# A change to a kernel

A Trainium2 kernel in raw Bass. Each change is traced through the code before it is run; then its result is given, and at the end why.

## The inputs

From the reference program:

~~~python
D_MODEL = 1024
BATCH = 1
SEQ = 256
DEPTH = 2
D_FF = 2816
NORM_EPS = 1e-6
HEAD_DIM = 64
ATT_PATTERNS = ((128, 1), (512, 4), (2048, 16))
N_ATT_GROUPS = len(ATT_PATTERNS)
HEADS_PER_GROUP = 8
N_ATT_HEADS = N_ATT_GROUPS * HEADS_PER_GROUP
ATT_OUT_DIM = HEADS_PER_GROUP * HEAD_DIM
ROPE_THETA = 10000.0
SSM_EXPAND = 2
D_INNER = SSM_EXPAND * D_MODEL
SSM_HEAD_DIM = 64
N_SSM_HEADS = D_INNER // SSM_HEAD_DIM
N_SSM_GROUPS = 4
HEADS_PER_SSM_GROUP = N_SSM_HEADS // N_SSM_GROUPS
D_STATE = 128
CONV_WIDTH = 4
SSD_CHUNK = 128
XBC_DIM = D_INNER + 2 * N_SSM_GROUPS * D_STATE
QKV_COLS = N_ATT_HEADS * HEAD_DIM
IN_SIZES = (QKV_COLS, QKV_COLS, QKV_COLS, D_INNER, XBC_DIM, N_SSM_HEADS, 2 * D_MODEL)
IN_SPLITS = tuple(int(v) for v in np.cumsum(IN_SIZES)[:-1])
N_IN = int(sum(IN_SIZES))
kernel_name = "hybrid_dilated_attn_ssd_macaron"
~~~

The reference program's inputs, by name, type and shape:

~~~text
x: float32 [1, 256, 1024]
ffn1_norm_w: float32 [2, 1024]
ffn1_w_gate: float32 [2, 1024, 2816]
ffn1_w_up: float32 [2, 1024, 2816]
ffn1_w_down: float32 [2, 2816, 1024]
mix_norm_w: float32 [2, 1024]
w_in: float32 [2, 1024, 11808]
b_gates: float32 [2, 2048]
q_norm_w: float32 [2, 64]
k_norm_w: float32 [2, 64]
conv_w: float32 [2, 4, 3072]
conv_b: float32 [2, 3072]
dt_bias: float32 [2, 32]
a_log: float32 [2, 32]
d_skip: float32 [2, 32]
ssm_norm_w: float32 [2, 2048]
w_att_proj: float32 [2, 512, 1024]
w_ssm_proj: float32 [2, 2048, 1024]
w_out: float32 [2, 1024, 1024]
ffn2_norm_w: float32 [2, 1024]
ffn2_w_gate: float32 [2, 1024, 2816]
ffn2_w_up: float32 [2, 1024, 2816]
ffn2_w_down: float32 [2, 2816, 1024]
~~~

## The kernel

This version passes the check below. Parts that the changes do not touch are left out, as marked.

~~~python
from contextlib import ExitStack
import numpy as np
import concourse.bass as bass
from concourse import mybir
F32 = mybir.dt.float32
F32R = mybir.dt.float32r
ALU = mybir.AluOpType
ACT = mybir.ActivationFunctionType
LN_EXP = "natural_log_exp_and_others"
P = 128
SEQ = 256
TILES = SEQ // P
DEPTH = 2
D_MODEL = 1024
KT = D_MODEL // P
D_FF = 2816
EPS = 1e-6
HEAD_DIM = 64
# ... lines 19 to 25 stand in the diff
SSM_GROUPS = 4
STATE = 128
TAPS = 4
XBC = D_INNER + 2 * SSM_GROUPS * STATE
N_IN = 3 * QKV + D_INNER + XBC + SSM_HEADS + 2 * D_MODEL
SCALE = HEAD_DIM ** -0.5
NEG = -1.0e30
PC = 256
PE_LEN = KT * PC
# ... lines 35 to 40 left out
XBC_P = [8, 9, 10, 11] + list(range(8))
# ... lines 42 to 44 left out
N_QK = len(XBC_P)
N_V = N_QK + 12
N_Z = N_V + 6
N_G = N_Z + 8
N_ATT = N_G + 8
N_SSM = N_ATT + 2
N_OUT = N_SSM + 8
N_MIX = N_OUT + 4
Y_SPLIT = (N_G + 3, N_G + 4, N_SSM + 2, N_SSM + 4)
SLOT_OF = (0, 2, 1)
GATE_SLOT, DOWN_SLOT, UP_SLOT = 0, 1, 2
USES = 2 * FI + N_MIX // 3
# ... lines 57 to 61 left out
K_ID, K_BLK, K_TRI, K_ONE, K_MASK, K_CS, K_SEL, K_NEG = 0, 128, 256, 384, 512, 1280, 1792, 1824
# ... lines 63 to 84 left out
    def __init__(self, sem, per_layer, before=0, unit=1):
        self.sem, self.per_layer, self.before, self.unit, self.seen = sem, per_layer, before, unit, 0
    def at(self, layer, count):
        return layer * (self.per_layer * self.unit) + (self.before + count) * self.unit
    def one(self, times=1):
        self.seen += times
        return self.sem, self.unit
# ... lines 92 to 95 left out
def program(nc, x, n1w, w1g, w1u, w1d, nmw, w_in, b_gates, q_norm, k_norm, conv_w, conv_b, dt_bias, a_log,
            d_skip, ssm_w, w_att, w_ssm, w_out, n2w, w2g, w2u, w2d, consts, out):
    with ExitStack() as ctx:
        def sb(name, shape, dt=F32):
            return ctx.enter_context(nc.sbuf_tensor(name, shape, dt))
        signals = []
        def signal(name, per_layer, before=0, unit=1):
            s = Signal(ctx.enter_context(nc.semaphore(name)), per_layer, before, unit)
            signals.append(s)
            return s
        con = sb("con", [P, NKEPT])
        con_r = sb("con_r", [P, 288], F32R)
        xT = sb("xT", [P, KT, SEQ])
        hH, hL = sb("hH", [P, KT, SEQ], F32R), sb("hL", [P, KT, SEQ], F32R)
        raw = [sb(f"raw{s}", [P, PE_LEN]) for s in range(3)]
        wH = [sb(f"wH{s}", [P, PE_LEN], F32R) for s in range(3)]
        wL = [sb(f"wL{s}", [P, PE_LEN], F32R) for s in range(3)]
# ... lines 113 to 119 stand in the diff
        ht = v_flat[:, 0:KT * SEQ].rearrange("p (k t) -> p k t", k=KT)
        dtw = v_flat[:, 2560:2560 + KT * SSM_HEADS]
        xs = sb("xs", [P, 16, SEQ])
# ... lines 123 to 126 left out
        with (nc.sbuf_tensor("bc", [P, 8, SEQ], F32) as bc,
              nc.sbuf_tensor("qraw", [P, 2, 512], F32) as qraw2, nc.sbuf_tensor("qn", [P, 2, 2, SEQ], F32) as qn2):
            pass
        attH, attL = sb("attH", [P, 4, SEQ], F32R), sb("attL", [P, 4, SEQ], F32R)
# ... lines 131 to 135 left out
        yH, yL = sb("yH", [P, 2, 4, SEQ], F32R), sb("yL", [P, 2, 4, SEQ], F32R)
        acc = [sq[:, i, :] for i in range(2)]
        zs = acc
        qraw, qn = [qraw2[:, i, :] for i in range(2)], [qn2[:, i, :, :] for i in range(2)]
        qsq = [sq[:, i, :] for i in range(2)]
        qrs = [sb(f"qrs{i}", [P, SEQ]) for i in range(2)]
        rstd = qrs[0]
        ropa, ropb = (sq[:, i, :].rearrange("p (a t) -> p a t", a=2) for i in (2, 3))
        dtu, dte, dtl, dtm = (qrs[1][:, 64 * i:64 * i + 64] for i in range(4))
        dt, ncum = (sb(n, [P, 64]) for n in ("dt", "ncum"))
        cumr = sb("cumr", [2 * SSM_HEADS, SEQ], F32R)
        cbt = sb("cbt", [P, 384])
# ... lines 148 to 160 stand in the diff
        ones = con[:, K_ONE:K_ONE + P]
        tri = con[:, K_TRI:K_TRI + SEQ]
        ident_r, neg_r, sel_r = con_r[:, 0:P], con_r[:, P:2 * P], con_r[:, 2 * P:2 * P + 32]
        raw_full = [signal(f"raw_full{s}", USES, unit=16) for s in range(3)]
        hi_ready = [signal(f"hi_ready{s}", USES) for s in range(3)]
        lo_ready = [signal(f"lo_ready{s}", USES, 1) for s in range(3)]
        used = [signal(f"panel_used{s}", USES, 1) for s in range(3)]
# ... lines 168 to 178 left out
        conv_bias, conv_tap, conv_silu = signal("conv_bias", 24), signal("conv_tap", 72), signal("conv_silu", 12)
        proj_read = signal("proj_read", N_ATT - N_QK)
        qk_ss, qk_ln, qk_rstd = signal("qk_ss", 12), signal("qk_ln", 12), signal("qk_rstd", 12)
        qn_ready, rope_ab, rope_ready = signal("qn_ready", 12), signal("rope_ab", 12), signal("rope_ready", 12)
        xt_done, xdt_ready = signal("xt_done", 8), signal("xdt_ready", 8)
        cb_done, cb_copied = signal("cb_done", 4), signal("cb_copied", 4)
# ... lines 185 to 194 stand in the diff
        att_read, ssm_done, ssm_read = signal("att_read", 4), signal("ssm_done", 3), signal("ssm_read", 4)
        mix_ready, mix_hi, mix_lo = signal("mix_ready", 4), signal("mix_hi", 4), signal("mix_lo", 4)
# ... lines 197 to 200 left out
        def use_of(n):
            return FI + n // 3
        block = ctx.enter_context(nc.Block())
        @block.sync
        def _(sp):
# ... lines 206 to 264 left out
            sp.dma_start(out.rearrange("b (t p) n -> p (b t) n", p=P),
                         v_flat[:, 0:KT * SEQ].rearrange("p (t n) -> p t n", t=TILES)).then_inc(stored, 16)
            sp.wait_ge(stored, 16)
        @block.gpsimd
        def _(pool):
            pool.sem_inc(lo_ready[UP_SLOT].sem, 1)
            def split_lo(l, use, times=1):
                s = UP_SLOT
                pool.wait_ge(hi_ready[s].sem, hi_ready[s].at(l, use + 1))
                nc.gpsimd.tensor_tensor(wL[s][:, :], raw[s][:, :], wH[s][:, :], ALU.subtract).then_inc(*lo_ready[s].one(times))
            def split_lo_qk(l, use):
                s = UP_SLOT
                pool.wait_ge(hi_ready[s].sem, hi_ready[s].at(l, use + 1))
# ... lines 278 to 304 stand in the diff
        def _(act):
            act.wait_ge(ld_con, 32)
            act.activation(con_r[:, 0:P], ident, ACT.Copy)
            act.activation(con_r[:, P:2 * P], con_tail[:, K_NEG - NKEPT:K_NEG - NKEPT + P], ACT.Copy)
            act.activation(con_r[:, 2 * P:2 * P + 32], con_tail[:, K_SEL - NKEPT:K_SEL - NKEPT + 32], ACT.Copy).then_inc(con_ready, 1)
            def split_hi(l, s, use, times=1):
                act.wait_ge(raw_full[s].sem, raw_full[s].at(l, use + 1))
                act.wait_ge(used[s].sem, used[s].at(l, use))
                act.activation(wH[s][:, :], raw[s][:, :], ACT.Copy).then_inc(*hi_ready[s].one(times))
            def split_mix(l, n):
                s, use = SLOT_OF[n % 3], use_of(n)
                if not N_QK <= n < N_V:
                    return split_hi(l, s, use)
                act.wait_ge(raw_full[s].sem, raw_full[s].at(l, use + 1))
                act.wait_ge(used[s].sem, used[s].at(l, use))
                for f in range(2):
                    ins = act.activation(halves_out(wH[s], f), halves_in(raw[s], f), ACT.Copy)
                ins.then_inc(*hi_ready[s].one())
            def norm(l, k):
                for j in range(4):
                    act.wait_ge(x_ready.sem, x_ready.at(l, 4 * k + j + 1))
                    act.activation(sq[:, j, :].rearrange("p (c t) -> p c t", c=2), xT[:, 2 * j:2 * j + 2, :], ACT.Square).then_inc(*sq_ready.one())
                act.preload_act_table_set(LN_EXP)
                act.wait_ge(ss_done.sem, ss_done.at(l, k + 1))
                act.activation(rstd[:, :], bank(6, 0, SEQ), ACT.Ln, bias=eps[:, :], scale=1.0 / D_MODEL).then_inc(*ln_done.one())
                act.wait_ge(ln_done.sem, ln_done.at(l, k + 1))
                act.activation(rstd[:, :], rstd[:, :], ACT.Exp, scale=-0.5).then_inc(*rstd_ready.one())
                for j in range(4):
                    act.wait_ge(hn_ready.sem, hn_ready.at(l, 4 * k + j + 1))
                    act.activation(hH[:, 2 * j:2 * j + 2, :], ht[:, 2 * j:2 * j + 2, :], ACT.Copy).then_inc(*hhi.one())
# ... lines 335 to 412 left out
            def qk_rms(l, i):
                act.wait_ge(qk_ss.sem, qk_ss.at(l, i + 1))
                if i >= 2:
                    act.wait_ge(qn_ready.sem, qn_ready.at(l, i - 1))
                act.activation(qrs[i % 2][:, :], bank(6, (i % 2) * SEQ, (i % 2 + 1) * SEQ), ACT.Ln, bias=eps[:, :],
                               scale=1.0 / HEAD_DIM).then_inc(*qk_ln.one())
                act.wait_ge(qk_ln.sem, qk_ln.at(l, i + 1))
                act.activation(qrs[i % 2][:, :], qrs[i % 2][:, :], ACT.Exp, scale=-0.5).then_inc(*qk_rstd.one())
            def copy_cb(l, g):
# ... lines 422 to 424 left out
                act.activation(cbt[:, :], bank(7, 0, 384), ACT.Copy).then_inc(*cb_copied.one())
# ... lines 426 to 434 left out
            def copy_pt(l, sl):
                act.wait_ge(pt_done.sem, pt_done.at(l, sl + 1))
# ... lines 437 to 448 stand in the diff
            def y_square(l, g):
                act.wait_ge(yz_ready.sem, yz_ready.at(l, 8))
                if g >= 2:
                    act.wait_ge(yss_done.sem, yss_done.at(l, g - 1))
                act.activation(sq[:, 2 * (g % 2):2 * (g % 2) + 2, :].rearrange("p a (c t) -> p (a c) t", c=2),
                               xs[:, 4 * g:4 * g + 4, :], ACT.Square).then_inc(*ysq_ready.one())
            def y_rms(l, g):
                act.preload_act_table_set(LN_EXP)
                act.wait_ge(yss_done.sem, yss_done.at(l, g + 1))
                if g >= 2:
                    act.wait_ge(yn_ready.sem, yn_ready.at(l, g - 1))
                act.activation(yrs[g % 2][:, :], bank(g % 2, 0, SEQ), ACT.Ln, bias=eps[:, :], scale=1.0 / 512).then_inc(*ysln.one())
                act.wait_ge(ysln.sem, ysln.at(l, g + 1))
                act.activation(yrs[g % 2][:, :], yrs[g % 2][:, :], ACT.Exp, scale=-0.5).then_inc(*yrstd.one())
            def y_hi(l, g):
# ... lines 464 to 467 left out
                act.activation(yH[:, g % 2, :, :], xs[:, 4 * g:4 * g + 4, :], ACT.Copy).then_inc(*yhi.one())
            def mixer(l):
# ... lines 470 to 472 left out
                act.activation(dtwH[:, :], dtw[:, :], ACT.Copy).then_inc(*dtw_hi.one())
                norm(l, 1)
                dt_steps(l)
                for s in range(N_OUT):
# ... lines 477 to 480 left out
                    if s == 3:
                        act.wait_ge(cum_done.sem, cum_done.at(l, 1))
                        act.activation(cumr[0:32, :], bank(7, 64, 320, 0, 32), ACT.Copy).then_inc(*dt_act.one())
# ... lines 484 to 490 left out
                    if t >= 0 and t % 4 == 0 and t // 4 < SSM_GROUPS:
                        copy_cb(l, t // 4)
# ... lines 493 to 500 stand in the diff
                    if 0 <= w - 1 < 4:
                        y_square(l, w - 1)
                    if 0 <= w - 2 < 4:
# ... lines 504 to 513 stand in the diff
                act.activation(hH[:, 2 * j:2 * j + 2, :], gates[:, 2 * j:2 * j + 2, :], ACT.Copy).then_inc(*mix_hi.one())
            act.wait_ge(pro_dve, 1)
# ... lines 516 to 521 left out
        def _(dve):
# ... lines 523 to 544 left out
            def split_mix(l, n):
                s = SLOT_OF[n % 3]
                if s == UP_SLOT:
                    return
                if not N_QK <= n < N_V:
                    return split_lo(l, s, use_of(n))
                dve.wait_ge(hi_ready[s].sem, hi_ready[s].at(l, use_of(n) + 1))
                for f in range(2):
                    ins = dve.tensor_tensor(halves_out(wL[s], f), halves_in(raw[s], f), halves_out(wH[s], f), ALU.subtract)
                ins.then_inc(*lo_ready[s].one())
# ... lines 555 to 581 left out
            def ffn(l, f):
                use0, e0 = (0, USES - FI)[f], f * FI
                def hidden(i, times=1):
# ... lines 585 to 588 left out
                    dve.tensor_tensor(hidL[:, :], hid[:, :], hidH[:, :], ALU.subtract).then_inc(*hidlo.one(times))
# ... lines 590 to 602 left out
            def taps(l, n):
                b, ch = 4 + n % 2, 2 * XBC_P[n]
                for d in range(1, TAPS):
                    for j in range(2):
# ... lines 607 to 613 left out
                        dve.scalar_tensor_tensor(out=a, in0=bank(b, j * SEQ, (j + 1) * SEQ - d), scalar=prm[:, col:col + 1], in1=a,
                                                 op0=ALU.mult, op1=ALU.add).then_inc(*conv_tap.one())
            def qk_norm(l, i):
# ... lines 617 to 627 stand in the diff
                dve.tensor_tensor(xdt[:, g, tile, :].rearrange("p (h c) -> p h c", h=8),
                                  bank(3).rearrange("p (h c) -> p h c", h=8), d, ALU.mult).then_inc(*xdt_ready.one())
            def l_matrices(l, k):
                for hh in range(2):
# ... lines 632 to 634 left out
                    dve.tensor_tensor(dec[hh][:, :], dec[hh][:, :], cbt[:, :], ALU.mult).then_inc(*l_ready.one())
            def y_skip(l, k):
                dve.wait_ge(y_done.sem, y_done.at(l, k + 1))
                dve.scalar_tensor_tensor(out=xs[:, k, :], in0=xs[:, k, :], scalar=prm[:, C_DSK + k:C_DSK + k + 1],
                                         in1=bank(2, (k % 2) * SEQ, (k % 2 + 1) * SEQ), op0=ALU.mult, op1=ALU.add).then_inc(*ys_ready.one())
            def y_gate(l, i):
                dve.wait_ge(proj_read.sem, proj_read.at(l, N_Z - N_QK + i + 1))
                dve.wait_ge(ys_ready.sem, ys_ready.at(l, 16))
                dve.tensor_tensor(xs[:, 2 * i:2 * i + 2, :], xs[:, 2 * i:2 * i + 2, :],
                                  zs[i % 2][:, :].rearrange("p (c t) -> p c t", c=2), ALU.mult).then_inc(*yz_ready.one())
            def copy_pt(l, sl):
                dve.wait_ge(pt_done.sem, pt_done.at(l, sl + 1))
                if sl >= 1:
# ... lines 648 to 658 stand in the diff
                dve.wait_ge(pro_dve, 1)
                dve.wait_ge(s_done.sem, s_done.at(l, sl + 1))
                dve.tensor_tensor_reduce(per_group(sm[:, 0:384]), per_group(bank(0, 0, 384)), mask[:, :, P:SEQ], 1.0, NEG, ALU.add, ALU.max,
                                         smax[:, 0:1]).then_inc(*smax_ready.one())
                dve.tensor_tensor_reduce(per_group(sm[:, 384:1152]), per_group(psm[:, 512:1280]), mask[:, :, :], 1.0, NEG, ALU.add, ALU.max,
# ... lines 664 to 675 stand in the diff
                    ins = dve.scalar_tensor_tensor(out=xs[:, c, :], in0=xs[:, c, :], scalar=prm[:, C_SSM + c:C_SSM + c + 1],
                                                   in1=yrs[g % 2][:, :], op0=ALU.mult, op1=ALU.mult)
                ins.then_inc(*yn_ready.one())
            def y_lo(l, g):
                dve.wait_ge(yhi.sem, yhi.at(l, g + 1))
                dve.tensor_tensor(yL[:, g % 2, :, :], xs[:, 4 * g:4 * g + 4, :], yH[:, g % 2, :, :],
                                  ALU.subtract).then_inc(*ylo.one())
            def gate_att(l, a):
                s = SLOT_OF[(N_ATT + a) % 3]
                dve.wait_ge(used[s].sem, used[s].at(l, use_of(N_ATT + a) + 1))
                dve.wait_ge(proj_read.sem, proj_read.at(l, N_ATT - N_QK))
                for b in (2 * a, 2 * a + 1):
                    dve.tensor_tensor(gates[:, 2 * b:2 * b + 2, :], bank(4 + b).rearrange("p (c t) -> p c t", c=2),
                                      gates[:, 2 * b:2 * b + 2, :], ALU.mult).then_inc(*att_read.one())
            def merge(l, j):
                if j < 3:
                    dve.wait_ge(ssm_done.sem, ssm_done.at(l, j + 1))
                else:
                    n = N_OUT - 1
                    dve.wait_ge(used[SLOT_OF[n % 3]].sem, used[SLOT_OF[n % 3]].at(l, use_of(n) + 1))
                gs, ga = gates[:, 8 + 2 * j:10 + 2 * j, :], gates[:, 2 * j:2 * j + 2, :]
                dve.tensor_tensor(gs, bank(j).rearrange("p (c t) -> p c t", c=2), gs, ALU.mult).then_inc(*ssm_read.one())
                dve.wait_ge(ssm_read.sem, ssm_read.at(l, j + 1))
                dve.wait_ge(att_read.sem, att_read.at(l, j + 1))
                dve.tensor_tensor(ga, ga, gs, ALU.add).then_inc(*mix_ready.one())
                dve.wait_ge(mix_hi.sem, mix_hi.at(l, j + 1))
                dve.tensor_tensor(hL[:, 2 * j:2 * j + 2, :], ga, hH[:, 2 * j:2 * j + 2, :], ALU.subtract).then_inc(*mix_lo.one())
            def mixer(l):
                split_mix(l, 0)
                dve.wait_ge(dtw_hi.sem, dtw_hi.at(l, 1))
                dve.tensor_tensor(dtwL[:, :], dtw[:, :], dtwH[:, :], ALU.subtract).then_inc(*dtw_lo.one())
# ... lines 707 to 711 left out
                dve.tensor_tensor(d3(dts), bank(7, 0, 64).rearrange("p (t h) -> p t h", t=TILES),
                                  per_head(prm[:, C_DTB:C_DTB + 32]), ALU.add).then_inc(*dt_dve.one())
                dve.wait_ge(dt_dve.sem, dt_dve.at(l, 1))
                dve.tensor_scalar(dtm[:, :], dts[:, :], 0.0, None, ALU.max).then_inc(*dt_dve.one())
                for s in range(N_OUT):
                    if 0 <= s - 1 < N_QK:
                        taps(l, s - 1)
                    if s == 1:
                        dve.wait_ge(dt_act.sem, dt_act.at(l, 4))
                        dve.wait_ge(dt_dve.sem, dt_dve.at(l, 2))
                        dve.tensor_tensor(dt[:, :], dtm[:, :], dtl[:, :], ALU.add).then_inc(*dt_dve.one())
                        dve.wait_ge(dt_dve.sem, dt_dve.at(l, 3))
                        dve.scalar_tensor_tensor(out=d3(dta), in0=d3(dt), scalar=-1.0, in1=per_head(aexp[:, :]),
                                                 op0=ALU.mult, op1=ALU.mult).then_inc(*dt_dve.one())
                    if s == 3:
                        dve.wait_ge(cum_done.sem, cum_done.at(l, 1))
                        dve.wait_ge(dt_act.sem, dt_act.at(l, 5))
# ... lines 729 to 734 stand in the diff
                        x_times_dt(l, t // 4, t % 4)
                    if 0 <= t - 1 < 16:
# ... lines 737 to 740 left out
                    if 0 <= u - 1 < 8:
                        y_gate(l, u - 1)
# ... lines 743 to 749 stand in the diff
                    if 0 <= w - 2 < 4:
                        y_norm(l, w - 2)
                    if s in Y_SPLIT:
# ... lines 753 to 764 stand in the diff
                dve.wait_ge(prm_ready.sem, prm_ready.at(l, 1))
                ffn(l, 0)
# ... lines 767 to 769 left out
            for t in range(TILES):
                dve.wait_ge(fin_pe, t + 1)
                dve.tensor_copy(v_flat[:, t * D_MODEL:(t + 1) * D_MODEL], psm[:, 1024 * t:1024 * t + 1024]).then_inc(fin_dve, 1)
        @block.tensor
        def _(pe):
            for s in range(3):
                pe.sem_inc(used[s].sem, 1)
# ... lines 777 to 795 left out
            def split_ready(l, s, use):
                pe.wait_ge(hi_ready[s].sem, hi_ready[s].at(l, use + 1))
                pe.wait_ge(lo_ready[s].sem, lo_ready[s].at(l, use + 1))
            def product(o, wh, wl, xh, xl, first, last, shared=False):
                pe.matmul(o, wh, xh, start=first, stop=False, skip_group_check=shared)
                pe.matmul(o, wh, xl, start=False, stop=False, skip_group_check=shared)
                return pe.matmul(o, wl, xh, start=False, stop=last, skip_group_check=shared)
            def panel(s, b, ready=None):
                for c in range(2):
                    for k in range(KT):
                        if c == 0 and ready is not None:
                            ready(k)
                        w0 = k * PC + c * P
# ... lines 809 to 823 left out
            def ffn(l, f):
# ... lines 825 to 831 left out
                def down(i, times=1, first=False, last=False):
                    split_ready(l, DOWN_SLOT, use0 + i)
                    pe.wait_ge(hidlo.sem, hidlo.at(l, e0 + i + 1))
                    for c in range(KT):
                        for k in range(2):
                            w0 = k * D_MODEL + c * P
# ... lines 838 to 868 left out
            def cumulate(l):
                pe.wait_ge(dt_dve.sem, dt_dve.at(l, 4))
                pe.matmul(bank(7, 64, 320, 0, 32), dta[:, 0:32], tri, start=True, stop=False)
                pe.matmul(bank(7, 192, 320, 0, 32), dta[:, 32:64], tri[:, 0:P], start=False, stop=True)
                pe.matmul(bank(7, 320, 352), tri[:, 0:P], dta[:, 0:32], start=True, stop=True)
# ... lines 874 to 886 stand in the diff
                    pe.wait_ge(xdt_ready.sem, xdt_ready.at(l, 2 * g + tile))
                for c in range(4):
                    ins = pe.transpose(bank(3, c * P, (c + 1) * P), xs[:, 4 * g + c, tile * P:(tile + 1) * P], ident)
# ... lines 890 to 923 left out
            def scores(l, sl):
                if sl == 0:
                    pe.wait_ge(rope_ready.sem, rope_ready.at(l, 12))
                    pe.wait_ge(dec_ready.sem, dec_ready.at(l, 32))
                    pe.wait_ge(ys_ready.sem, ys_ready.at(l, 16))
                else:
# ... lines 930 to 945 stand in the diff
                    pe.wait_ge(pt_act.sem, pt_act.at(l, sl))
                    pe.wait_ge(pt_dve.sem, pt_dve.at(l, sl))
                for i in range(9):
                    g, j = divmod(i, 3)
                    c = (g * P, 384 + g * SEQ, 384 + g * SEQ + P)[j]
                    o = bank(2, 256, 384) if i == 8 else bank((3, 6)[i // 4], (i % 4) * P, (i % 4 + 1) * P)
                    ins = pe.transpose(o, sm[:, c:c + P], ident)
                ins.then_inc(*pt_done.one())
            def p_times_v(l, sl):
# ... lines 955 to 985 stand in the diff
                for n in range(N_ATT):
                    if n == 2:
                        cumulate(l)
                    t = n - N_QK
                    if 0 <= t - 2 < 12:
                        qk_sum(l, t - 2)
                    if t >= 0 and t % 4 < 2 and t // 4 < SSM_GROUPS:
                        x_transpose(l, t // 4, t % 4)
                    if t >= 0 and t % 4 == 0 and t // 4 < SSM_GROUPS:
                        cb(l, t // 4)
                    if 0 <= t - 1 < 16:
                        decay_sums(l, t - 1)
# ... lines 998 to 1009 stand in the diff
                    s, b = SLOT_OF[n % 3], 4 + n % 2
                    bank_free(l, n)
                    split_ready(l, s, use_of(n))
                    if N_V <= n < N_Z:
                        for tile in range(TILES):
                            for k in range(KT):
                                ts = slice(tile * P, (tile + 1) * P)
                                ins = product(bank(b, tile * PC, (tile + 1) * PC), hH[:, k, ts], hL[:, k, ts],
                                              wH[s][:, k * PC:(k + 1) * PC], wL[s][:, k * PC:(k + 1) * PC], k == 0, k == KT - 1)
                    else:
                        ins = panel(s, b)
                    ins.then_inc(*used[s].one())
                for a in range(2):
                    n = N_ATT + a
# ... lines 1024 to 1030 stand in the diff
                            w0 = k * 512 + c * P
# ... lines 1032 to 1038 stand in the diff
                    pe.wait_ge(ylo.sem, ylo.at(l, g + 1))
# ... lines 1040 to 1053 stand in the diff
                    split_ready(l, s, use_of(n))
                    if j == 0:
# ... lines 1056 to 1060 left out
                    ins.then_inc(*used[s].one())
# ... lines 1062 to 1090 left out
~~~

## The check

Each version is built for the chip and then run in the instruction-level simulator with its race detector on. The run must end, and the outputs must be finite and agree with the reference within bounds. A version can fail by a data race, a semaphore race, a deadlock, NaN or inf, wrong values, a read of memory that it has not written, or a refusal by the build. The simulator fills memory that was never written with NaN and refuses most reads of bytes that still belong to an earlier tile. The race detector takes semaphore waits and drains, with what follows from them, as order. Queue order serves between TensorE's matmuls and transposes, except in the row-tile case below; on another engine it does not order a compute instruction's write after an earlier compute instruction's read, whatever the distance. It also counts as data races, when nothing orders them, two engines on one PSUM bank and 32-partition quadrant, reads included; two matmuls from different row tiles of one tiling mode into one bank and quadrant; and two Pool instructions in which different Q7 cores both read or both write the same 16 partitions, the cores being counted from each operand's start partition. A wait on an engine's compute instruction covers its earlier compute instructions. Most reads of SBUF or PSUM bytes last written under another tensor's name are refused, padding included.

## Change 1, to the kernel above

~~~diff
--- before.py
+++ after.py
@@ -19,7 +19,8 @@
 HALF = HEAD_DIM // 2
 GROUPS = 3
 SLOTS = 8
-QKV = GROUPS * SLOTS * HEAD_DIM
+N_ATT_HEADS = GROUPS * SLOTS
+QKV = N_ATT_HEADS * HEAD_DIM
 ATT_DIM = SLOTS * HEAD_DIM
 D_INNER = 2 * D_MODEL
 SSM_HEADS = D_INNER // 64
@@ -113,7 +114,7 @@
         sq = sb("sq", [P, 4, 512])
         prm_all = sb("prm_all", [P, DEPTH * NPRM])
         prm = sb("prm", [P, NPRM])
-        qk = sb("qk", [P, 4, 6, SEQ])
+        qk = sb("qk", [P, 2, N_ATT_HEADS // 2, SEQ])
         gates = qk[:, :, :, :].rearrange("p a b t -> p (a b) t")
         v = sb("v", [P, TILES, QKV])
         v_flat = v[:, :, :].rearrange("p t n -> p (t n)")
@@ -148,13 +149,16 @@
         dec = [sb(f"dec{i}", [P, 384]) for i in range(2)]
         scratch = xdt[:, :, :, :].rearrange("p g t n -> p (g t n)")
         sm, pt = scratch[:, 0:1152], scratch[:, 1152:2304]
+        att_tok = scratch[:, 2304:3328].rearrange("p (t n) -> p t n", t=TILES)
         dts, dta, aexp = scratch[:, 1152:1216], scratch[:, 1216:1280], scratch[:, 1280:1312]
         sg, hid = scratch[:, 0:512], scratch[:, 512:1024]
         small = sb("small", [P, 16])
-        smax, negm, psum_, pinv = (small[:, 2 * i:2 * i + 2] for i in range(4))
-        eps = small[:, 8:9]
+        smax, negm, psum_ = (small[:, 2 * i:2 * i + 2] for i in range(3))
+        pinv = [small[:, 6 + 2 * i:8 + 2 * i] for i in range(2)]
+        eps = small[:, 10:11]
         yrs = qrs
         psm = ctx.enter_context(nc.psum_tensor("psm", [P, 8 * 512], F32))
+        att_turned_out = psm[:, 1024:2048].rearrange("p (c t) -> p c t", t=SEQ)
         def bank(b, lo=0, hi=512, p0=0, p1=P):
             return psm[p0:p1, b * 512 + lo:b * 512 + hi]
         ident = con[:, K_ID:K_ID + P]
@@ -185,10 +189,12 @@
         decay_sum, dec_ready, l_ready = signal("decay_sum", 32), signal("dec_ready", 32), signal("l_ready", 32)
         y_done, ys_ready = signal("y_done", 16), signal("ys_ready", 16)
         s_done, smax_ready, negm_ready = signal("s_done", 8), signal("smax_ready", 16), signal("negm_ready", 8)
-        p_exp, p_inv, p_ready = signal("p_exp", 8), signal("p_inv", 8), signal("p_ready", 8)
+        p_exp, p_inv = signal("p_exp", 8), signal("p_inv", 8)
         pt_done, pt_act, pt_dve = signal("pt_done", 8), signal("pt_act", 8), signal("pt_dve", 8)
         pt_last = signal("pt_last", 8)
-        pv_done, att_hi, att_lo = signal("pv_done", 8), signal("att_hi", 8), signal("att_lo", 8)
+        pv_done, att_tok_ready, att_turned = signal("pv_done", 8), signal("att_tok_ready", 8), signal("att_turned", 1)
+        att_hi, att_lo = signal("att_hi", 1), signal("att_lo", 1)
+        qsq_added, ysq_added = signal("qsq_added", 12), signal("ysq_added", 8)
         yz_ready, ysq_ready, yss_done = signal("yz_ready", 8), signal("ysq_ready", 4), signal("yss_done", 4)
         ysln, yrstd, yn_ready = signal("ysln", 4), signal("yrstd", 4), signal("yn_ready", 4)
         yhi, ylo = signal("yhi", 4), signal("ylo", 4)
@@ -278,27 +284,36 @@
                 for f in range(2):
                     ins = nc.gpsimd.tensor_tensor(halves_out(wL[s], f), halves_in(raw[s], f), halves_out(wH[s], f), ALU.subtract)
                 ins.then_inc(*lo_ready[s].one())
-            def rope(l, i):
-                which, c = 2 * (i // 6), i % 6
-                par = i % 2
+            def rope_products(l, i):
                 cs = con[:, K_CS:K_CS + 512].rearrange("p (a t) -> p a t", a=2)
                 pool.wait_ge(qn_ready.sem, qn_ready.at(l, i + 1))
                 if i >= 1:
                     pool.wait_ge(rope_ready.sem, rope_ready.at(l, i))
-                nc.gpsimd.tensor_tensor(ropa[:, :, :], qn[par][:, 0:1, :].to_broadcast([P, 2, SEQ]), cs, ALU.mult)
-                nc.gpsimd.tensor_tensor(ropb[:, :, :], qn[par][:, 1:2, :].to_broadcast([P, 2, SEQ]), cs, ALU.mult).then_inc(*rope_ab.one())
-                pool.wait_ge(rope_ab.sem, rope_ab.at(l, i + 1))
-                nc.gpsimd.tensor_tensor(qk[:, which, c, :], ropa[:, 0, :], ropb[:, 1, :], ALU.subtract)
-                nc.gpsimd.tensor_tensor(qk[:, which + 1, c, :], ropb[:, 0, :], ropa[:, 1, :], ALU.add).then_inc(*rope_ready.one())
+                nc.gpsimd.tensor_tensor(ropa[:, :, :], qn[i % 2][:, 0:1, :].to_broadcast([P, 2, SEQ]), cs, ALU.mult)
+                nc.gpsimd.tensor_tensor(ropb[:, :, :], qn[i % 2][:, 1:2, :].to_broadcast([P, 2, SEQ]), cs, ALU.mult).then_inc(*rope_ab.one())
+            def add_squares(l, i):
+                pool.wait_ge(proj_read.sem, proj_read.at(l, i + 1))
+                q = qsq[i % 2]
+                nc.gpsimd.tensor_tensor(q[:, 0:SEQ], q[:, 0:SEQ], q[:, SEQ:512], ALU.add).then_inc(*qsq_added.one())
+            def add_y_squares(l, g):
+                a, b = sq[:, 2 * (g % 2), :], sq[:, 2 * (g % 2) + 1, :]
+                pool.wait_ge(ysq_ready.sem, ysq_ready.at(l, g + 1))
+                nc.gpsimd.tensor_tensor(a, a, b, ALU.add).then_inc(*ysq_added.one())
+                pool.wait_ge(ysq_added.sem, ysq_added.at(l, 2 * g + 1))
+                nc.gpsimd.tensor_tensor(a[:, 0:SEQ], a[:, 0:SEQ], a[:, SEQ:512], ALU.add).then_inc(*ysq_added.one())
             with pool.Fori(0, DEPTH) as l:
                 with pool.Fori(0, FI) as i:
                     split_lo(l, i, FI)
                 for s in range(-2, N_MIX - 2):
-                    if 0 <= s - 2 - N_QK < 12:
-                        rope(l, s - 2 - N_QK)
+                    if 0 <= s - 1 - N_QK < 12:
+                        add_squares(l, s - 1 - N_QK)
+                    if 0 <= s - N_G < SSM_GROUPS:
+                        add_y_squares(l, s - N_G)
                     n = s + 2
                     if SLOT_OF[n % 3] == UP_SLOT:
                         (split_lo_qk if N_QK <= n < N_V else split_lo)(l, use_of(n))
+                    if 0 <= s - 2 - N_QK < 12:
+                        rope_products(l, s - 2 - N_QK)
                 with pool.Fori(0, FI) as i:
                     split_lo(l, USES - FI + i, FI)
         @block.scalar
@@ -437,12 +452,13 @@
                 if sl >= 1:
                     act.wait_ge(pv_done.sem, pv_done.at(l, sl))
                 act.activation(pt[:, 0:512], bank(3), ACT.Copy).then_inc(*pt_act.one())
-            def attn_hi(l, sl):
-                r = 64 * (sl % 2)
-                act.wait_ge(pv_done.sem, pv_done.at(l, sl + 1))
-                act.activation(attH[r:r + 64, sl // 2, :], bank(7, 0, 256, r, r + 64), ACT.Copy).then_inc(*att_hi.one())
+            def attn_hi(l):
+                act.wait_ge(att_turned.sem, att_turned.at(l, 1))
+                act.activation(attH[:, :, :], att_turned_out, ACT.Copy).then_inc(*att_hi.one())
             def softmax_exp(l, sl):
                 act.wait_ge(negm_ready.sem, negm_ready.at(l, sl + 1))
+                if sl >= 1:
+                    act.wait_ge(p_inv.sem, p_inv.at(l, sl))
                 act.activation(sm[:, 0:384], sm[:, 0:384], ACT.Exp, bias=negm[:, 0:1], scale=SCALE, accum_out=psum_[:, 0:1])
                 act.activation(sm[:, 384:1152], sm[:, 384:1152], ACT.Exp, bias=negm[:, 1:2], scale=SCALE,
                                accum_out=psum_[:, 1:2]).then_inc(*p_exp.one())
@@ -493,8 +509,8 @@
                     u = s - N_Z
                     if 0 <= u - 1 < SLOTS:
                         copy_pt(l, u - 1)
-                    if 0 <= u - 2 < SLOTS:
-                        attn_hi(l, u - 2)
+                    if u == SLOTS + 3:
+                        attn_hi(l)
                     if 0 <= u < SLOTS:
                         softmax_exp(l, u)
                     w = s - N_G
@@ -504,10 +520,11 @@
                         y_rms(l, w - 2)
                     if s in Y_SPLIT:
                         y_hi(l, Y_SPLIT.index(s))
-                    split_mix(l, s + 2)
+                    if s + 2 <= N_OUT:
+                        split_mix(l, s + 2)
                 for j in range(4):
                     mixed_hi(l, j)
-                for n in range(N_OUT + 2, N_MIX):
+                for n in range(N_OUT + 1, N_MIX):
                     split_mix(l, n)
             def mixed_hi(l, j):
                 act.wait_ge(mix_ready.sem, mix_ready.at(l, j + 1))
@@ -617,11 +634,20 @@
                 w = C_QK + 2 * (i // 6)
                 dve.wait_ge(qk_rstd.sem, qk_rstd.at(l, i + 1))
                 if i >= 2:
-                    dve.wait_ge(rope_ready.sem, rope_ready.at(l, i - 1))
+                    dve.wait_ge(rope_ab.sem, rope_ab.at(l, i - 1))
                 for f in range(2):
                     ins = dve.scalar_tensor_tensor(out=qn[i % 2][:, f, :], in0=qraw[i % 2][:, f * SEQ:(f + 1) * SEQ],
                                                    scalar=prm[:, w + f:w + f + 1], in1=qrs[i % 2][:, :], op0=ALU.mult, op1=ALU.mult)
                 ins.then_inc(*qn_ready.one())
+            def rope(l, i):
+                which, c = i // 6, i % 6
+                dve.wait_ge(rope_ab.sem, rope_ab.at(l, i + 1))
+                for h in range(4):
+                    r, to = slice(32 * h, 32 * h + 32), 64 * (h % 2)
+                    chunk = 2 * c + h // 2
+                    dve.tensor_tensor(qk[to:to + 32, which, chunk, :], ropa[r, 0, :], ropb[r, 1, :], ALU.subtract)
+                    ins = dve.tensor_tensor(qk[to + 32:to + 64, which, chunk, :], ropb[r, 0, :], ropa[r, 1, :], ALU.add)
+                ins.then_inc(*rope_ready.one())
             def x_times_dt(l, g, tile):
                 dve.wait_ge(xt_done.sem, xt_done.at(l, 2 * g + tile + 1))
                 d = dt[:, 32 * tile + 8 * g:32 * tile + 8 * g + 8].rearrange("p (h a) -> p h a", a=1).to_broadcast([P, 8, 64])
@@ -648,11 +674,15 @@
                     dve.wait_ge(pv_done.sem, pv_done.at(l, sl))
                 dve.tensor_copy(pt[:, 1024:1152], bank(2, 256, 384)).then_inc(*pt_last.one())
                 dve.tensor_copy(pt[:, 512:1024], bank(6)).then_inc(*pt_dve.one())
-            def attn_lo(l, sl):
-                r = 64 * (sl % 2)
-                dve.wait_ge(att_hi.sem, att_hi.at(l, sl + 1))
-                dve.tensor_tensor(attL[r:r + 64, sl // 2, :], bank(7, 0, 256, r, r + 64), attH[r:r + 64, sl // 2, :],
-                                  ALU.subtract).then_inc(*att_lo.one())
+            def attn_out(l, sl):
+                dve.wait_ge(pv_done.sem, pv_done.at(l, sl + 1))
+                for tile in range(TILES):
+                    ins = dve.tensor_scalar(att_tok[:, tile, sl * HEAD_DIM:(sl + 1) * HEAD_DIM],
+                                            bank(7, tile * HEAD_DIM, (tile + 1) * HEAD_DIM), pinv[sl % 2][:, tile:tile + 1], None, ALU.mult)
+                ins.then_inc(*att_tok_ready.one())
+            def attn_lo(l):
+                dve.wait_ge(att_hi.sem, att_hi.at(l, 1))
+                dve.tensor_tensor(attL[:, :, :], att_turned_out, attH[:, :, :], ALU.subtract).then_inc(*att_lo.one())
             def softmax_max(l, sl):
                 per_group = lambda t: t.rearrange("p (g k) -> p g k", g=GROUPS)
                 mask = per_group(con[:, K_MASK:K_MASK + GROUPS * SEQ])
@@ -664,12 +694,11 @@
                                          smax[:, 1:2]).then_inc(*smax_ready.one())
                 dve.wait_ge(smax_ready.sem, smax_ready.at(l, 2 * sl + 2))
                 dve.tensor_scalar(negm[:, :], smax[:, :], -SCALE, None, ALU.mult).then_inc(*negm_ready.one())
-            def softmax_norm(l, sl):
+            def softmax_inv(l, sl):
                 dve.wait_ge(p_exp.sem, p_exp.at(l, sl + 1))
-                dve.reciprocal(pinv[:, :], psum_[:, :]).then_inc(*p_inv.one())
-                dve.wait_ge(p_inv.sem, p_inv.at(l, sl + 1))
-                dve.tensor_scalar(sm[:, 0:384], sm[:, 0:384], pinv[:, 0:1], None, ALU.mult)
-                dve.tensor_scalar(sm[:, 384:1152], sm[:, 384:1152], pinv[:, 1:2], None, ALU.mult).then_inc(*p_ready.one())
+                if sl >= 2:
+                    dve.wait_ge(att_tok_ready.sem, att_tok_ready.at(l, sl - 1))
+                dve.reciprocal(pinv[sl % 2][:, :], psum_[:, :]).then_inc(*p_inv.one())
             def y_norm(l, g):
                 dve.wait_ge(yrstd.sem, yrstd.at(l, g + 1))
                 for c in range(4 * g, 4 * g + 4):
@@ -729,6 +758,8 @@
                         dve.tensor_scalar(ncum[:, :], bank(7, 320, 384), -1.0, None, ALU.mult).then_inc(*dt_dve.one())
                         dve.tensor_tensor(cumr[32:64, :], bank(7, 64, 320, 0, 32), cumr[0:32, :], ALU.subtract).then_inc(*dt_dve.one())
                     t = s - N_QK
+                    if 0 <= t - 3 < 12:
+                        rope(l, t - 3)
                     if 0 <= t - 2 < 12:
                         qk_norm(l, t - 2)
                     if t >= 0 and t % 4 < 2 and t // 4 < SSM_GROUPS:
@@ -743,7 +774,9 @@
                     if 0 <= u - 1 < SLOTS:
                         copy_pt(l, u - 1)
                     if 0 <= u - 2 < SLOTS:
-                        attn_lo(l, u - 2)
+                        attn_out(l, u - 2)
+                    if u == SLOTS + 3:
+                        attn_lo(l)
                     if 0 <= u < SLOTS:
                         softmax_max(l, u)
                     w = s - N_G
@@ -753,12 +786,13 @@
                         y_lo(l, Y_SPLIT.index(s))
                     if s in (N_ATT + 1, N_ATT + 2):
                         gate_att(l, s - N_ATT - 1)
-                    split_mix(l, s + 2)
+                    if s + 2 <= N_OUT:
+                        split_mix(l, s + 2)
                     if 0 <= u < SLOTS:
-                        softmax_norm(l, u)
+                        softmax_inv(l, u)
                 for j in range(4):
                     merge(l, j)
-                for n in range(N_OUT + 2, N_MIX):
+                for n in range(N_OUT + 1, N_MIX):
                     split_mix(l, n)
             with dve.Fori(0, DEPTH) as l:
                 dve.tensor_copy(prm[:, :], prm_all[:, bass.ds(l * NPRM, NPRM)]).then_inc(*prm_ready.one())
@@ -874,13 +908,12 @@
                 pe.matmul(bank(7, 352, 384), ones, dta[:, 0:32], start=True, stop=False)
                 pe.matmul(bank(7, 352, 384), tri[:, 0:P], dta[:, 32:64], start=False, stop=True).then_inc(*cum_done.one())
             def qk_sum(l, i):
-                pe.wait_ge(proj_read.sem, proj_read.at(l, i + 1))
+                pe.wait_ge(qsq_added.sem, qsq_added.at(l, i + 1))
                 if i >= 1:
                     pe.wait_ge(qk_ln.sem, qk_ln.at(l, i))
                 o = bank(6, (i % 2) * SEQ, (i % 2 + 1) * SEQ)
                 blk = con[:, K_BLK:K_BLK + P]
-                pe.matmul(o, blk, qsq[i % 2][:, 0:SEQ], start=True, stop=False)
-                pe.matmul(o, blk, qsq[i % 2][:, SEQ:512], start=False, stop=True).then_inc(*qk_ss.one())
+                pe.matmul(o, blk, qsq[i % 2][:, 0:SEQ], start=True, stop=True).then_inc(*qk_ss.one())
             def x_transpose(l, g, tile):
                 pe.wait_ge(conv_silu.sem, conv_silu.at(l, 6 + 2 * g))
                 if g or tile:
@@ -930,16 +963,14 @@
                     pe.wait_ge(smax_ready.sem, smax_ready.at(l, 2 * sl))
                     pe.wait_ge(pt_last.sem, pt_last.at(l, sl))
                 for g in range(GROUPS):
-                    c, h = divmod(SLOTS * g + sl, 4)
-                    r = slice(32 * h, 32 * h + 32)
-                    for f in range(2):
-                        pe.matmul(bank(0, g * P, (g + 1) * P), qk[r, f, c, 0:P], qk[r, 2 + f, c, 0:P], start=(f == 0), stop=(f == 1))
-                    for f in range(2):
-                        ins = pe.matmul(psm[:, 512 + g * SEQ:512 + (g + 1) * SEQ], qk[r, f, c, P:SEQ], qk[r, 2 + f, c, :],
-                                        start=(f == 0), stop=(f == 1))
+                    c, h = divmod(SLOTS * g + sl, 2)
+                    r = slice(64 * h, 64 * h + 64)
+                    pe.matmul(bank(0, g * P, (g + 1) * P), qk[r, 0, c, 0:P], qk[r, 1, c, 0:P], start=True, stop=True)
+                    ins = pe.matmul(psm[:, 512 + g * SEQ:512 + (g + 1) * SEQ], qk[r, 0, c, P:SEQ], qk[r, 1, c, :],
+                                    start=True, stop=True)
                 ins.then_inc(*s_done.one())
             def p_transpose(l, sl):
-                pe.wait_ge(p_ready.sem, p_ready.at(l, sl + 1))
+                pe.wait_ge(p_exp.sem, p_exp.at(l, sl + 1))
                 if sl == 0:
                     pe.wait_ge(qk_ln.sem, qk_ln.at(l, 12))
                 else:
@@ -955,31 +986,44 @@
                 pe.wait_ge(pt_act.sem, pt_act.at(l, sl + 1))
                 pe.wait_ge(pt_dve.sem, pt_dve.at(l, sl + 1))
                 pe.wait_ge(proj_read.sem, proj_read.at(l, N_Z - N_QK))
-                if sl >= 2:
-                    pe.wait_ge(att_lo.sem, att_lo.at(l, sl - 1))
-                r = 64 * (sl % 2)
-                for g in range(GROUPS):
-                    c = g * ATT_DIM + sl * HEAD_DIM
-                    pe.matmul(bank(7, 0, 256, r, r + 64), v[:, 0, c:c + 64], pt[:, 3 * g * P:(3 * g + 2) * P], start=(g == 0), stop=False)
-                    ins = pe.matmul(bank(7, 128, 256, r, r + 64), v[:, 1, c:c + 64], pt[:, (3 * g + 2) * P:(3 * g + 3) * P],
-                                    start=False, stop=(g == GROUPS - 1))
+                if sl >= 1:
+                    pe.wait_ge(att_tok_ready.sem, att_tok_ready.at(l, sl))
+                for tile in range(TILES):
+                    o = bank(7, tile * HEAD_DIM, (tile + 1) * HEAD_DIM)
+                    blocks = [(g, key) for g in range(GROUPS) for key in range(tile + 1)]
+                    for g, key in blocks:
+                        c, j = g * ATT_DIM + sl * HEAD_DIM, 3 * g + tile + key
+                        ins = pe.matmul(o, pt[:, j * P:(j + 1) * P], v[:, key, c:c + HEAD_DIM],
+                                        start=((g, key) == blocks[0]), stop=((g, key) == blocks[-1]))
                 ins.then_inc(*pv_done.one())
+            def att_transpose(l):
+                pe.wait_ge(att_tok_ready.sem, att_tok_ready.at(l, SLOTS))
+                for c in range(4):
+                    for tile in range(TILES):
+                        o = c * SEQ + tile * P
+                        ins = pe.transpose(psm[:, 1024 + o:1024 + o + P], att_tok[:, tile, c * P:(c + 1) * P], ident)
+                ins.then_inc(*att_turned.one())
             def y_sum(l, g):
-                pe.wait_ge(ysq_ready.sem, ysq_ready.at(l, g + 1))
+                pe.wait_ge(ysq_added.sem, ysq_added.at(l, 2 * g + 2))
                 if g < 2:
                     pe.wait_ge(smax_ready.sem, smax_ready.at(l, 16))
                 else:
                     pe.wait_ge(ysln.sem, ysln.at(l, g - 1))
-                for c in range(4):
-                    ins = pe.matmul(bank(g % 2, 0, SEQ), ones, sq[:, 2 * (g % 2) + c // 2, (c % 2) * SEQ:(c % 2 + 1) * SEQ],
-                                    start=(c == 0), stop=(c == 3))
-                ins.then_inc(*yss_done.one())
+                pe.matmul(bank(g % 2, 0, SEQ), ones, sq[:, 2 * (g % 2), 0:SEQ], start=True, stop=True).then_inc(*yss_done.one())
             def bank_free(l, n):
                 m = n - 2
                 if 0 <= m < N_QK:
                     pe.wait_ge(conv_tap.sem, conv_tap.at(l, 6 * m + 6))
                 elif m >= N_QK:
                     pe.wait_ge(proj_read.sem, proj_read.at(l, m - N_QK + 1))
+            def ssm_chunk(m, c):
+                s, g = SLOT_OF[(N_SSM + m) % 3], m // 2
+                for k in range(2):
+                    w0, y = k * D_MODEL + c * P, 2 * (m % 2) + k
+                    ins = product(bank(c // 2, (c % 2) * SEQ, (c % 2 + 1) * SEQ), wH[s][:, w0:w0 + P], wL[s][:, w0:w0 + P],
+                                  yH[:, g % 2, y, :], yL[:, g % 2, y, :], m == 0 and c % 2 == 0 and k == 0,
+                                  m == 7 and k == 1, shared=True)
+                return ins
             def mixer(l):
                 norm_sum(l, 1)
                 dt_product(l)
@@ -998,12 +1042,14 @@
                     if 0 <= t - 2 < 16:
                         ssd(l, t - 2)
                     u = n - N_Z
+                    if 0 <= u - 2 < SLOTS:
+                        p_times_v(l, u - 2)
                     if 0 <= u - 1 < SLOTS:
                         p_transpose(l, u - 1)
-                    if 0 <= u - 2 < SLOTS:
-                        p_times_v(l, u - 2)
                     if 0 <= u < SLOTS:
                         scores(l, u)
+                    if u == SLOTS + 2:
+                        att_transpose(l)
                     w = n - N_G
                     if 0 <= w - 2 < 4:
                         y_sum(l, w - 2)
@@ -1024,7 +1070,7 @@
                     s = SLOT_OF[n % 3]
                     split_ready(l, s, use_of(n))
                     if a == 0:
-                        pe.wait_ge(att_lo.sem, att_lo.at(l, SLOTS))
+                        pe.wait_ge(att_lo.sem, att_lo.at(l, 1))
                         pe.wait_ge(proj_read.sem, proj_read.at(l, N_ATT - N_QK))
                     for c in range(4):
                         for k in range(4):
@@ -1032,7 +1078,7 @@
                             ins = product(bank(4 + 2 * a + c // 2, (c % 2) * SEQ, (c % 2 + 1) * SEQ), wH[s][:, w0:w0 + P], wL[s][:, w0:w0 + P],
                                           attH[:, k, :], attL[:, k, :], k == 0, k == 3)
                     ins.then_inc(*used[s].one())
-                for m in range(8):
+                for m in range(6):
                     n, g = N_SSM + m, m // 2
                     s = SLOT_OF[n % 3]
                     split_ready(l, s, use_of(n))
@@ -1040,14 +1086,20 @@
                     if m == 0:
                         pe.wait_ge(ysln.sem, ysln.at(l, 4))
                     for c in range(KT):
-                        for k in range(2):
-                            w0, y = k * D_MODEL + c * P, 2 * (m % 2) + k
-                            ins = product(bank(c // 2, (c % 2) * SEQ, (c % 2 + 1) * SEQ), wH[s][:, w0:w0 + P], wL[s][:, w0:w0 + P],
-                                          yH[:, g % 2, y, :], yL[:, g % 2, y, :], m == 0 and c % 2 == 0 and k == 0,
-                                          m == 7 and k == 1, shared=True)
-                        if m == 7 and c in (1, 3, 5):
-                            ins.then_inc(*ssm_done.one())
+                        ins = ssm_chunk(m, c)
                     ins.then_inc(*used[s].one())
+                last = [SLOT_OF[(N_SSM + m) % 3] for m in (6, 7)]
+                for m, s in zip((6, 7), last):
+                    split_ready(l, s, use_of(N_SSM + m))
+                pe.wait_ge(ylo.sem, ylo.at(l, 4))
+                for c in range(KT):
+                    ins = ssm_chunk(6, c)
+                    if c == KT - 1:
+                        ins.then_inc(*used[last[0]].one())
+                    ins = ssm_chunk(7, c)
+                    if c in (1, 3, 5):
+                        ins.then_inc(*ssm_done.one())
+                ins.then_inc(*used[last[1]].one())
                 for j in range(4):
                     n = N_OUT + j
                     s = SLOT_OF[n % 3]
~~~

### Trace

1. Hunks in order.
- Constant `N_ATT_HEADS`; `QKV` is still 1536.
- `qk` goes from [P,4,6,256] to [P,2,12,256]; `gates` views it.
- `att_tok` takes scratch 2304:3328; `pinv` becomes two pairs, small 6:10; `eps` moves to column 10; `att_turned_out` covers banks 2 and 3.
- Signals: `p_ready` goes; `att_tok_ready`, `att_turned`, `qsq_added` and `ysq_added` come; `att_hi` and `att_lo` drop to 1.
- Pool: RoPE products, `add_squares`, `add_y_squares`. ACT: one `attn_hi`, a `p_inv` wait, a shifted split.
- DVE: `rope`, `attn_out`, one `attn_lo`, `softmax_inv`, a shifted split.
- PE: single-matmul sums, 64-row scores, new `p_times_v`, `att_transpose`, last two SSM panels interleaved.

2. Numbers: N_QK=12, N_V=24, N_Z=30, N_G=38, N_ATT=46, N_SSM=48, N_OUT=56, N_MIX=60. `qk` holds 6144 floats both ways. `xdt` is 4·2·512=4096 wide, so 3328 fits. `small` is 16 wide.

3. RoPE layout. For i=0, h=3: r=96:128, to=64, chunk=1, rows 64:96 and 96:128. Head 4c+h=3 should be chunk 1, odd half: it matches. For i=11: which=1, c=5, h=3 gives chunk 11, the last. `scores` uses divmod(8g+sl, 2); g=2, sl=7 gives 23, chunk 11, h=1. The signs match the removed Pool lines. Both DVE inputs start at r, hence in one quadrant, and both matmul operands share r.

4. RoPE ordering. Does Pool overwrite `ropa` under DVE? `rope_products(i)` waits `rope_ready` at i, so `rope(i-1)` is over. Is `qn` overwritten early? `qk_norm(i)` waits `rope_ab` at i-1, so products i-2 are complete, and that increment covers the uncounted first product. Cycle check, i=5: Pool issues products 5 at s=19 and needs DVE `rope(4)` at s=19, which needs products 4 from Pool's s=18. DVE `qk_norm(5)` follows `rope(4)` in s=19. Order is acyclic. The last, `rope(11)`, is at s=26, before `scores(0)` at 30.

5. Query/key squares. `add_squares(i)` waits the same `proj_read` i+1 on which PE formerly read `qsq`; PE now waits `qsq_added` i+1, so any earlier guard through PE also covers Pool. The in-place add maps each element onto itself. All Pool operands start at partition 0, so each core keeps its own partitions; no cross-core pair arises.

6. Y squares. Pool at s=38 waits `ysq_ready` 1, which ACT gives at s=39. Pool then splits panel 40. Does ACT s=39 depend on panel 40? `y_square(0)` needs `yz_ready` 8, from DVE `y_gate(7)` on panel 37; no. Pool at s=41 waits ACT's `y_square(3)` at s=42, which needs `yss_done` 2 from PE n=41 before Pool's panel 43 split; PE needs 43 only at n=43. No cycle. `ysq_added` reads 2g+1 between the two adds, and PE waits 2g+2, ending at 8. For g≥2, overwriting `sq` waits `yss_done`, which follows the Pool adds. `y_square(1)` overwrites rows 2 and 3 after `yz_ready` 8, a DVE increment later than `rope(11)`.

7. Softmax. Is P used unnormalised correctly? `attn_out` multiplies query rows of each tile by `pinv` column tile, and `accum_out` filled `psum_` column 0 for 0:384 and column 1 for 384:1152. Right. `softmax_exp(sl)` waits `p_inv` at sl, so the reciprocal read `psum_` first. `smax` and `negm` overwrites follow DVE's `p_exp` wait, which stays in `softmax_inv`.

8. Does `attn_out(sl)` read `pinv` without a wait on its reciprocal? The Trainium skill (VectorE: DVE Perf Modes) says the pipeline drain does not make a same-engine read-after-write safe. The DVE wait is `pv_done` sl+1; PE had waited `pt_dve` sl+1, whose `copy_pt(sl)` follows `softmax_inv(sl)` in DVE's queue. A wait on an engine's compute instruction covers its earlier compute instructions, so it is ordered; sl=7 too (reciprocal s=37, copy s=38, output s=39). Overwrite at sl≥2 waits `att_tok_ready` sl-1, i.e. output sl-2. Across layers, DVE's `att_hi` wait goes back through `att_turned` to count 8.

9. `p_times_v`. j=3g+tile+key: tile 0 gives 3g; tile 1 gives 3g+1 and 3g+2. Transposes place i=0..8 as (tile 0 key 0), (tile 1 key 0), (tile 1 key 1). Match. The output [query, 64] sits in bank 7, columns 0:64 and 64:128. Tile 1's start clears the bank's bits, but the Trainium skill (PSUM — Partial Sum Buffer) says bits, not data, and tile 0's group is already finished. The next head waits `att_tok_ready` sl before writing bank 7.

10. Attention schedule at u=4. PE: PV(2) needs pt copies from step 3 and `attn_out(1)` from step 3; then transpose(3), needing `exp(3)` of step 3; then scores(4), needing `pt_last` 4. DVE: copy_pt(3), needing `pt_done` 4 and `pv_done` 3, then attn_out(2), max(4), inv(4). Each wait points at earlier work or work already queued. `sm` is rewritten only after `pt_done`. Bank 2's transpose waits `p_exp`, which follows the maxima that read bank 2.

11. Scores of neighbouring heads use different 64-row tiles in one bank. The Trainium skill (PSUM — Partial Sum Buffer) says such TensorE writes can collide. Within one sl, 8g+sl has constant parity, and the next sl waits `smax_ready` 2sl, following `s_done`. Ordered.

12. `att_tok` overwrites scratch: `scores(0)` had waited `ys_ready` 16, past `y_done` 16, so the SSD reads are over, and pt ends at 2304. Transposes at n=40 write banks 2 and 3; PE's `pt_act` 8 and `pt_dve` 8 waits ended their readers. Column c·256+tile·128 gives head sl at chunk sl//2, row 64(sl%2), as before. ACT reads first, DVE waits `att_hi`, and PE waits `att_lo` before banks 2 and 3 are reused by SSM. The subtract has only one PSUM input.

13. SSM tail. Chunks 6 and 7 alternate; starts occur only at m=0, so accumulation holds. After c=1 bank 0 is final, and `ssm_done` 1 admits DVE; later PE writes go to banks 1 to 3. Panels 54, 55, 56 and 57 use slots 0, 2, 1 and 0. Splits of 54 and 55 come at s=52 and 53, before PE's joint wait. Split 57 needs `used` of 54, now after the merges; PE gives it without waiting for a merge.

14. Left-out lines hold the ACT projection code, SP code and part of the allocation; the printed waits suffice where they matter. Three more semaphores and unchanged tensor sizes do not raise a space question. The riskiest access is `attn_out`'s read of `pinv`, closed through `pt_dve` and `pv_done`; next is Pool waiting one step ahead on `ysq_ready`, closed by step 6. No fault stands, so a pass is expected.

Verdict before the run: it passes the check (chance of passing: 84 in 100).

### Result

The version passed the check.

## Why change 1 passed

A near version failed with a data race:

~~~text
RaceCondition: Serialization hazard (Pool instruction with Q7 core 0 reading SBUF partitions 32-47 then Pool instruction with Q7 core 2 reading SBUF partitions 32-47): the earlier instruction is Pool instruction #40 and engine Pool is only synchronized with Pool instructions through #36 when the current instruction issues; two Q7 cores both reading, or both writing, the same 16 SBUF partitions at the same time can corrupt data and hang the Pool engine (seen on trn2 hardware). Make the Pool engine wait for the earlier instruction's completion before it issues the current one.
Earlier instruction:
[cut]
~~~

From that version to this one:

~~~diff
--- before.py
+++ after.py
@@ -285,20 +285,11 @@
                     ins = nc.gpsimd.tensor_tensor(halves_out(wL[s], f), halves_in(raw[s], f), halves_out(wH[s], f), ALU.subtract)
                 ins.then_inc(*lo_ready[s].one())
-            def rope(l, i):
-                which, c = i // 6, i % 6
-                par = i % 2
+            def rope_products(l, i):
                 cs = con[:, K_CS:K_CS + 512].rearrange("p (a t) -> p a t", a=2)
                 pool.wait_ge(qn_ready.sem, qn_ready.at(l, i + 1))
                 if i >= 1:
                     pool.wait_ge(rope_ready.sem, rope_ready.at(l, i))
-                nc.gpsimd.tensor_tensor(ropa[:, :, :], qn[par][:, 0:1, :].to_broadcast([P, 2, SEQ]), cs, ALU.mult)
-                nc.gpsimd.tensor_tensor(ropb[:, :, :], qn[par][:, 1:2, :].to_broadcast([P, 2, SEQ]), cs, ALU.mult).then_inc(*rope_ab.one())
-                pool.wait_ge(rope_ab.sem, rope_ab.at(l, i + 1))
-                for h in range(4):
-                    r, to = slice(32 * h, 32 * h + 32), 64 * (h % 2)
-                    chunk = 2 * c + h // 2
-                    nc.gpsimd.tensor_tensor(qk[to:to + 32, which, chunk, :], ropa[r, 0, :], ropb[r, 1, :], ALU.subtract)
-                    ins = nc.gpsimd.tensor_tensor(qk[to + 32:to + 64, which, chunk, :], ropb[r, 0, :], ropa[r, 1, :], ALU.add)
-                ins.then_inc(*rope_ready.one())
+                nc.gpsimd.tensor_tensor(ropa[:, :, :], qn[i % 2][:, 0:1, :].to_broadcast([P, 2, SEQ]), cs, ALU.mult)
+                nc.gpsimd.tensor_tensor(ropb[:, :, :], qn[i % 2][:, 1:2, :].to_broadcast([P, 2, SEQ]), cs, ALU.mult).then_inc(*rope_ab.one())
             def add_squares(l, i):
                 pool.wait_ge(proj_read.sem, proj_read.at(l, i + 1))
@@ -319,9 +310,9 @@
                     if 0 <= s - N_G < SSM_GROUPS:
                         add_y_squares(l, s - N_G)
-                    if 0 <= s - 2 - N_QK < 12:
-                        rope(l, s - 2 - N_QK)
                     n = s + 2
                     if SLOT_OF[n % 3] == UP_SLOT:
                         (split_lo_qk if N_QK <= n < N_V else split_lo)(l, use_of(n))
+                    if 0 <= s - 2 - N_QK < 12:
+                        rope_products(l, s - 2 - N_QK)
                 with pool.Fori(0, FI) as i:
                     split_lo(l, USES - FI + i, FI)
@@ -644,9 +635,18 @@
                 dve.wait_ge(qk_rstd.sem, qk_rstd.at(l, i + 1))
                 if i >= 2:
-                    dve.wait_ge(rope_ready.sem, rope_ready.at(l, i - 1))
+                    dve.wait_ge(rope_ab.sem, rope_ab.at(l, i - 1))
                 for f in range(2):
                     ins = dve.scalar_tensor_tensor(out=qn[i % 2][:, f, :], in0=qraw[i % 2][:, f * SEQ:(f + 1) * SEQ],
                                                    scalar=prm[:, w + f:w + f + 1], in1=qrs[i % 2][:, :], op0=ALU.mult, op1=ALU.mult)
                 ins.then_inc(*qn_ready.one())
+            def rope(l, i):
+                which, c = i // 6, i % 6
+                dve.wait_ge(rope_ab.sem, rope_ab.at(l, i + 1))
+                for h in range(4):
+                    r, to = slice(32 * h, 32 * h + 32), 64 * (h % 2)
+                    chunk = 2 * c + h // 2
+                    dve.tensor_tensor(qk[to:to + 32, which, chunk, :], ropa[r, 0, :], ropb[r, 1, :], ALU.subtract)
+                    ins = dve.tensor_tensor(qk[to + 32:to + 64, which, chunk, :], ropb[r, 0, :], ropa[r, 1, :], ALU.add)
+                ins.then_inc(*rope_ready.one())
             def x_times_dt(l, g, tile):
                 dve.wait_ge(xt_done.sem, xt_done.at(l, 2 * g + tile + 1))
@@ -759,4 +759,6 @@
                         dve.tensor_tensor(cumr[32:64, :], bank(7, 64, 320, 0, 32), cumr[0:32, :], ALU.subtract).then_inc(*dt_dve.one())
                     t = s - N_QK
+                    if 0 <= t - 3 < 12:
+                        rope(l, t - 3)
                     if 0 <= t - 2 < 12:
                         qk_norm(l, t - 2)
~~~

The easiest place to break was Pool's RoPE. The rule is in the check, and the message repeats it but for the counting of cores: two Pool instructions in which different Q7 cores both read, or both write, the same 16 partitions need a wait or an explicit drain between them, cores being counted from each operand's start.

The near version ran `nc.gpsimd.tensor_tensor(qk[to:to + 32, ...], ropa[r, 0, :], ropb[r, 1, :], ALU.subtract)` and its add on 32-row slices. For h=1, `r` starts at 32, so core 0 reads partitions 32-47. A later 128-row Pool instruction reads them with core 2. The wait `rope_ready.at(l, i)` stood only before the next products, while a panel split or `add_squares` could come first. If #36 is the product that `rope_ab` covers, #40 is the h=1 add; the partner is likely such a split or `add_squares`, since the message names no source line.

Here the sliced work is DVE's `rope`. Pool keeps `rope_products` and the two squares functions, whose operands start at partition 0, so core k always has partitions 16k to 16k+15. DVE waits `rope_ab.at(l, i + 1)`, and Pool waits `rope_ready.at(l, i)` before rewriting `ropa` and `ropb`. Both DVE inputs start at `r`, one quadrant.

On a chip. No chip run of this version is shown, and a pass in the simulator leaves that open.

The trace in hindsight. The forecast was right. Step 5 decided it: "All Pool operands start at partition 0"; it tied this only to the squares add and did not set it against the sliced RoPE that now runs on DVE. Step 14 ranked the `pinv` read as riskiest; the near run puts the Pool partition rule nearer to breaking. Step 5's earlier guard on `qsq` and the operands behind `halves_out` and `halves_in` rest on left-out lines, as do the ACT parts of steps 6 and 14. The pass settles, for the simulator, the doubts on the `ysq_ready` cycle, on `pinv` and on the interleaved panels.

To carry over. When work on partition slices is put on or taken off Pool, list each operand's start partition and check that a wait or an explicit drain separates it from every earlier Pool instruction in which a different core also reads, or also writes, the same 16 partitions.
